# A change to a kernel

A Trainium2 kernel in Tile. Each change is traced through the code before it is run; then its result is given, and at the end why.

## The inputs

From the reference program:

~~~python
D_MODEL = 2048
BATCH = 1
SEQ = 512
DEPTH = 2
DEC_BATCH = 8
DEC_SEQ = 8
PAST_LEN = 4096
PAGE_SIZE = 128
D_MIX = D_MODEL
POOL_WIDTH = D_MIX // 2
POOL_WINDOWS = (2, 4, 8, 16)
POOL_GROUPS = len(POOL_WINDOWS)
POOL_GROUP_DIM = POOL_WIDTH // POOL_GROUPS
POOL_BUF = max(POOL_WINDOWS) - 1
RET_WIDTH = D_MIX - POOL_WIDTH
RET_HEADS = 4
RET_DK = RET_WIDTH // RET_HEADS
RET_DV = RET_WIDTH // RET_HEADS
RET_CHUNK = 128
ROPE_BASE = 10000.0
PLE_DIM = 256
EPS = 1e-6
SPLITS = (POOL_WIDTH, 2 * POOL_WIDTH, 2 * POOL_WIDTH + RET_HEADS * RET_DK,
          2 * POOL_WIDTH + 2 * RET_HEADS * RET_DK, 2 * POOL_WIDTH + 2 * RET_HEADS * RET_DK + RET_WIDTH)
IN_COLS = 2 * POOL_WIDTH + 2 * RET_HEADS * RET_DK + 2 * RET_WIDTH
kernel_name = "hybrid_pool_retention_decoder_step"
_drawn_inputs = setup_inputs
def setup_inputs(seed: int = 0) -> dict:
    key = jax.random.key(seed)
    ks = jax.random.split(key, 20)
    f32 = jnp.float32
    nrm = lambda k, shape, s: jax.random.normal(k, shape, f32) * s
    return {
        "x_prompt": nrm(ks[0], (BATCH, SEQ, D_MODEL), 1.0),
        "x_sample": nrm(ks[1], (DEC_BATCH, DEC_SEQ, D_MODEL), 1.0),
        "state_ret": nrm(ks[2], (DEPTH, DEC_BATCH, RET_HEADS, RET_DK, RET_DV), 0.5),
        "state_pool": nrm(ks[3], (DEPTH, DEC_BATCH, POOL_BUF, POOL_WIDTH), 1.0),
        "p_prompt": nrm(ks[4], (DEPTH, BATCH, SEQ, PLE_DIM), 1.0),
        "p_sample": nrm(ks[5], (DEPTH, DEC_BATCH, DEC_SEQ, PLE_DIM), 1.0),
        "w_in": nrm(ks[6], (DEPTH, D_MODEL, IN_COLS), D_MODEL ** -0.5),
        "w_pool": nrm(ks[7], (DEPTH, POOL_GROUPS, POOL_GROUP_DIM, POOL_GROUP_DIM), POOL_GROUP_DIM ** -0.5),
        "pool_scale": 1.0 + nrm(ks[8], (DEPTH, POOL_WIDTH), 0.02),
        "w_out": nrm(ks[9], (DEPTH, D_MIX, D_MODEL), D_MIX ** -0.5),
        "pre_g": 1.0 + nrm(ks[10], (DEPTH, D_MODEL), 0.02),
        "post_g": 1.0 + nrm(ks[11], (DEPTH, D_MODEL), 0.02),
        "w_ple": nrm(ks[12], (DEPTH, PLE_DIM, D_MODEL), PLE_DIM ** -0.5),
        "ple_g": 1.0 + nrm(ks[13], (DEPTH, D_MODEL), 0.02),
        "w_ple_gate": nrm(ks[14], (DEPTH, D_MODEL, D_MODEL), D_MODEL ** -0.5),
        "b_ple_gate": nrm(ks[15], (DEPTH, D_MODEL), 0.02),
    }
def setup_inputs(seed=0):
    import zlib
    import numpy as np
    out = dict(_drawn_inputs(seed))
    spreads = {}
    factors = {'pool_scale': 12.669, 'post_g': 7.836, 'ple_g': 15.225, 'b_ple_gate': 8.0}
    for name, (base, spread) in spreads.items():
        noise = np.random.default_rng([zlib.crc32(name.encode()), seed]).standard_normal(out[name].shape)
        drawn = base * np.exp(spread * noise) if base else spread * noise
        out[name] = __import__('jax').numpy.asarray(drawn.astype(out[name].dtype))
    for name, factor in factors.items():
        out[name] = (out[name] * factor).astype(out[name].dtype)
    return out
~~~

## The kernel

This version passes the check below.

~~~python
from contextlib import ExitStack
import concourse.bass as bass
import concourse.tile as tile
from concourse import mybir
from concourse._compat import with_exitstack
F32 = mybir.dt.float32
F32R = mybir.dt.float32r
I32 = mybir.dt.int32
AF = mybir.ActivationFunctionType
ALU = mybir.AluOpType
PSUM = bass.MemoryType.PSUM
P = 128
L = 2
KT = 16
NP = 512
NB = 8
NS = 8
NT = NP + NB * NS
HN = NT // 2
QN = NT // 4
NH = 4
DK = 256
WINDOWS = (2, 4, 8, 16)
BUF = 15
SEG = BUF + NS
EW = BUF + NP + NB * SEG
EPS = 1e-6
HB = 32
def half(ap, h):
    return ap[:, h * HN:(h + 1) * HN]
@with_exitstack
def decoder_kernel(ctx: ExitStack, tc: tile.TileContext, a, decay8):
    nc = tc.nc
    sb = ctx.enter_context(tc.tile_pool(name="sb", bufs=1))
    ps = ctx.enter_context(tc.tile_pool(name="ps", bufs=2, space=PSUM))
    BUFS = {"raw": 2, "wh": 5, "wl": 5, "S": 3, "long": 4, "tmp": 4, "d": 4, "part": 4, "x": 4, "u": 6, "g": 2, "smp": 2, "es": 2}
    def buf(tag, shape=(P, NT), dt=F32):
        return sb.tile(list(shape), dt, tag=tag, name=tag, bufs=BUFS.get(tag, 1))
    def slot(i, shape=(P, NT), dt=F32):
        return sb.tile(list(shape), dt, tag=f"m{i}", name=f"m{i}", bufs=1)
    class Ring:
        def __init__(self, first, n):
            self.first, self.n, self.i = first, n, 0
        def tile(self, shape=(P, NT), dt=F32):
            t = slot(self.first + self.i, shape, dt)
            self.i = (self.i + 1) % self.n
            return t
    def tmp():
        return buf("tmp")
    def load_const(name, shape):
        t = sb.tile(shape, F32, name="c_" + name)
        nc.sync.dma_start(out=t, in_=a[name])
        return t
    ones = sb.tile([P, 32], F32, name="ones")
    nc.vector.memset(ones, 1.0)
    pick = sb.tile([P, 4, P], F32, name="pick")
    nc.vector.memset(pick, 0.0)
    for q in range(4):
        nc.vector.memset(pick[32 * q:32 * q + 1, q], 1.0)
    own_rows = sb.tile([P, 4], F32, name="own_rows")
    nc.vector.memset(own_rows, 0.0)
    for r in range(4):
        nc.vector.memset(own_rows[32 * r:32 * r + 32, r:r + 1], 1.0)
    def dram(name, n=KT):
        return [tc.dram_tile([P, NT], F32, name=f"{name}{i}") for i in range(n)]
    x_dram, m_dram = dram("x"), [dram(f"m{l}") for l in range(L)]
    ple_dram = [dram(f"ple{l}") for l in range(L)]
    gate_dram = [dram(f"gate{l}") for l in range(L)]
    operand_dram = [[tc.dram_tile([P, NT], F32R, name=f"operand{l}_{i}") for i in range(28)] for l in range(L)]
    proj_dram = [dram(f"proj{l}", 48) for l in range(L)]
    def split(hi, lo, src, scale=None):
        if scale is None:
            nc.scalar.copy(hi, src)
            return nc.vector.tensor_tensor(out=lo, in0=src, in1=hi.bitcast(F32), op=ALU.subtract)
        else:
            nc.scalar.activation(hi, src, AF.Copy, scale=scale)
            return nc.vector.scalar_tensor_tensor(
                out=lo, in0=src, scalar=scale, in1=hi.bitcast(F32), op0=ALU.mult, op1=ALU.subtract
            )
    last_split = [None]
    def load_weights(src):
        raw = buf("raw", (P, 16, P))
        nc.sync.dma_start(out=raw, in_=src)
        return raw
    def split_part(src):
        hi = buf("wh", (P, 4, P), F32R)
        lo = buf("wl", (P, 4, P), F32R)
        last_split[0] = split(hi, lo, src)
        return hi, lo
    def split_weights(raw, first, n):
        parts = [split_part(raw[:, c:c + 4]) for c in range(first, first + n, 4)]
        return [(parts[k // 4][0][:, k % 4], parts[k // 4][1][:, k % 4]) for k in range(n)]
    def mm3(out, wh, wl, xh, xl, start, stop, **kw):
        nc.tensor.matmul(out, wh, xh, start=start, stop=False, **kw)
        nc.tensor.matmul(out, wh, xl, start=False, stop=False, **kw)
        nc.tensor.matmul(out, wl, xh, start=False, stop=stop, **kw)
    def acc_tile():
        return ps.tile([P, 512], F32, tag="acc", name="acc", bufs=4)
    def mix_tile():
        return ps.tile([P, 512], F32, tag="po", name="po", bufs=2)
    def bank(shape):
        return ps.tile(list(shape), F32, tag="pb", name="pb", bufs=2)
    def gemm(w, xs, new=acc_tile, by_half=False):
        acc = [new()[:, :HN] for _ in range(2)]
        n = len(w)
        for hs in ((0,), (1,)) if by_half else ((0, 1),):
            for i, ((wh, wl), (xh, xl)) in enumerate(zip(w, xs)):
                for passno, (u, v) in enumerate(((wh, xh), (wh, xl), (wl, xh))):
                    for h in hs:
                        nc.tensor.matmul(
                            acc[h], u, v[:, h * HN:(h + 1) * HN],
                            start=(i == 0 and passno == 0), stop=(i == n - 1 and passno == 2),
                        )
        return acc
    def operand_set():
        return {n: [] for n in ("b11", "b12", "t1", "t2", "t3", "t4", "b21", "b22", "src")}
    def order(ops):
        stack = ExitStack()
        for at in ("tail", "tail_act"):
            if at in ops:
                stack.enter_context(tc.issue_after(ops[at].ins))
        return stack
    def own_slots(j):
        return [(lambda dims, i=i: slot(i, dims, F32R)) for i in (j, 4 + 2 * j, 5 + 2 * j, 12 + 2 * j, 13 + 2 * j, 20 + 2 * j, 21 + 2 * j)]
    def early_slots(j):
        return [(lambda dims, i=i: slot(i, dims, F32R)) for i in (j, 16 + 2 * j, 17 + 2 * j, 12 + 2 * j, 13 + 2 * j, 20 + 2 * j, 21 + 2 * j)]
    def spare_slots(j):
        tags = 3 * ["part"] + 2 * ["g"] + ["mask", "long"] if j else ["part"] + 6 * ["u"]
        return [(lambda dims, tag=tag: buf(tag, dims, F32R)) for tag in tags]
    def blocks(xs, pairs=range(4), ops=None, slots=own_slots, plain=None, gain=lambda k: None):
        ops = operand_set() if ops is None else ops
        new, x1 = {}, {}
        for j in pairs:
            new[j] = iter(slots(j))
            with order(ops):
                x1[j] = xs(2 * j)
            o = next(new[j])((P, 2, HN))
            split(o[:, 0], o[:, 1], x1[j][:, :HN], gain(2 * j))
            ops["b11"].append((o[:, 0], o[:, 1]))
            if plain:
                o = buf(plain, (P, 2, HN), F32R)
                split(o[:, 0], o[:, 1], x1[j][:, HN:], gain(2 * j))
                ops["b12"].append((o[:, 0], o[:, 1]))
        for j in pairs:
            with order(ops):
                x2 = xs(2 * j + 1)
            hi, lo = next(new[j])((P, NT)), next(new[j])((P, NT))
            split(hi, lo, x2, gain(2 * j + 1))
            ops["b21"].append((hi[:, :HN], lo[:, :HN]))
            ops["b22"].append((hi[:, HN:], lo[:, HN:]))
            ops["src"].append((x1[j], x2, new[j]))
        return ops
    def block_sums(eng, x1, x2, t12, t34):
        b11, b12 = x1[:, :HN], x1[:, HN:]
        b21, b22 = x2[:, :HN], x2[:, HN:]
        eng.tensor_tensor(out=t12[:, :HN], in0=b12, in1=b11, op=ALU.subtract)
        eng.tensor_tensor(out=t12[:, HN:], in0=b22, in1=t12[:, :HN], op=ALU.subtract)
        eng.tensor_tensor(out=t34[:, :HN], in0=b22, in1=b12, op=ALU.subtract)
        return eng.tensor_tensor(out=t34[:, HN:], in0=b21, in1=t12[:, HN:], op=ALU.subtract)
    def sums_of_blocks(ops, pairs=range(4), tag="u", engines=None, sums=None):
        for j in pairs:
            x1, x2, new = ops["src"][j]
            eng = engines[j] if engines else nc.vector
            if sums:
                t12, t34 = sums(2 * j), sums(2 * j + 1)
            else:
                t12, t34 = (buf(tag) for _ in range(2))
                with order(ops):
                    last = block_sums(eng, x1, x2, t12, t34)
                if eng is nc.vector:
                    ops["tail"] = last
            for src, n1, n2 in ((t12, "t1", "t2"), (t34, "t3", "t4")):
                hi, lo = next(new)((P, NT)), next(new)((P, NT))
                split(hi, lo, src)
                ops[n1].append((hi[:, :HN], lo[:, :HN]))
                ops[n2].append((hi[:, HN:], lo[:, HN:]))
        return ops
    def operands(xs, pairs=range(4), ops=None, tag="u", slots=own_slots):
        ops = operand_set() if ops is None else ops
        for j in pairs:
            blocks(xs, [j], ops, slots)
            sums_of_blocks(ops, [j], tag)
        return ops
    def plain_unit(raw, ops, d0, d1):
        for d, quads in ((d0, (0, 1)), (d1, (2, 3))):
            acc = [acc_tile()[:, :HN] for _ in range(2)]
            for i, quad in enumerate(quads):
                wh, wl = split_part(raw[:, 4 * quad:4 * quad + 4])
                if quad == 1:
                    ops["tail"] = last_split[0]
                for j in range(4):
                    xs = [ops[n][j] for n in (("b11", "b12") if i == 0 else ("b21", "b22"))]
                    for passno in range(3):
                        w = wl if passno == 2 else wh
                        for h in range(2):
                            nc.tensor.matmul(
                                acc[h], w[:, j], xs[h][passno == 1],
                                start=(i == 0 and j == 0 and passno == 0), stop=(i == 1 and j == 3 and passno == 2),
                            )
            for h in range(2):
                ops["tail_act"] = nc.scalar.copy(half(d, h), acc[h])
            yield
    def unit(raw, ops, d0, d1, first, eng):
        a11, a12, a21, a22 = (raw[:, 4 * i:4 * i + 4] for i in range(4))
        def combine(x, y, op, eng):
            s = buf("S", (P, 4, P))
            eng.tensor_tensor(out=s, in0=x, in1=y, op=op)
            return s
        def product(out, w, xs, start):
            wh, wl = split_part(w)
            for j, (xh, xl) in enumerate(xs):
                mm3(out, wh[:, j], wl[:, j], xh, xl, start and j == 0, j == 3, skip_group_check=True)
        def put(dst, src):
            if first:
                ops["tail_act"] = nc.scalar.copy(dst, src)
            else:
                nc.vector.tensor_tensor(out=dst, in0=dst, in1=src, op=ALU.add)
        def add(dst, src):
            return nc.vector.tensor_tensor(out=dst, in0=dst, in1=src, op=ALU.add)
        p, q = acc_tile()[:, :HN], acc_tile()[:, :HN]
        c11, c12, c21, c22 = d0[:, :HN], d0[:, HN:], d1[:, :HN], d1[:, HN:]
        s1 = combine(a21, a22, ALU.add, eng)
        product(p, a11, ops["b11"], True)
        put(c11, p)
        yield
        product(q, s1, ops["t1"], True)
        s2 = combine(s1, a11, ALU.subtract, nc.vector)
        s4 = combine(a12, s2, ALU.subtract, nc.vector)
        product(p, s2, ops["t2"], False)
        put(c12, p)
        s3 = combine(a11, a21, ALU.subtract, nc.vector)
        r = bank((P, HN))
        product(r, a12, ops["b21"], True)
        add(c11, r)
        product(p, s3, ops["t3"], False)
        put(c22, p)
        add(c22, q)
        yield
        product(p, a22, ops["t4"], False)
        put(c21, p)
        product(q, s4, ops["b22"], False)
        ops["tail"] = add(c12, q)
    def run_units(units):
        prev = None
        for u in units:
            next(u)
            if prev:
                next(prev, None)
            next(u)
            prev = u
        next(prev, None)
    def token_sums(sums, src, start, stop):
        for q in range(4):
            nc.tensor.matmul(sums[32 * q:32 * q + 32], ones, src[:, q * QN:(q + 1) * QN], start=start, stop=stop)
    def together(sums, srcs, start, stop):
        for i, src in enumerate(srcs):
            for q in range(4):
                mm = nc.tensor.matmul(
                    sums[32 * q:32 * q + 32], ones, src[:, q * QN:(q + 1) * QN],
                    start=start and i == 0, stop=stop and i == len(srcs) - 1,
                )
                if q == i == 0:
                    after_all(mm, [last_square[0]])
    def rsqrt(out, srcs, n, sums=None):
        if sums is None:
            sums = mix_tile()[:, :QN]
            for i, src in enumerate(srcs):
                token_sums(sums, src, i == 0, i == len(srcs) - 1)
        v, t, r = (w[:, i * QN:(i + 1) * QN] for w in (tmp(),) for i in range(3))
        nc.vector.tensor_scalar(v, sums, 1.0 / n, EPS, op0=ALU.mult, op1=ALU.add)
        nc.vector.tensor_scalar(r.bitcast(I32), v.bitcast(I32), 1, None, op0=ALU.logical_shift_right)
        nc.vector.tensor_scalar(r.bitcast(I32), r.bitcast(I32), -1.0, float(0x5F3759DF), op0=ALU.mult, op1=ALU.add)
        for _ in range(3):
            nc.vector.scalar_tensor_tensor(out=t, in0=r, scalar=-0.5, in1=r, op0=ALU.mult, op1=ALU.mult)
            nc.vector.tensor_tensor(out=t, in0=t, in1=v, op=ALU.mult)
            nc.vector.scalar_tensor_tensor(out=r, in0=t, scalar=1.5, in1=r, op0=ALU.add, op1=ALU.mult)
        for h in range(2):
            rows = mix_tile()[:, :HN]
            for q in (2 * h, 2 * h + 1):
                nc.tensor.matmul(rows[:, (q % 2) * QN:(q % 2 + 1) * QN], pick[:, q], r, start=True, stop=True)
            nc.scalar.copy(half(out, h), rows)
    last_square = [None]
    def after_all(ins, others):
        for other in others:
            tc.add_manual_dep(
                ins.ins, other.ins.name, mybir.DependencyInfo(mybir.DependencyClass.Sync, mybir.DependencyReason.DATA),
                reason="one burst",
            )
    def square(out, src):
        if isinstance(src, list):
            for h in range(2):
                last_square[0] = nc.scalar.activation(half(out, h), src[h], AF.Square)
        else:
            nc.scalar.activation(out, src, AF.Square)
    def square_into(acc, src, first):
        if first:
            square(acc, src)
        else:
            sq = tmp()
            square(sq, src)
            nc.vector.tensor_tensor(out=acc, in0=acc, in1=sq, op=ALU.add)
    warm = buf("mask", (P, 2, P))
    nc.gpsimd.memset(warm, 0.0)
    idle = bank((P, P))
    for _ in range(12):
        nc.tensor.matmul(idle, warm[:, 0], warm[:, 1], start=True, stop=True)
    vec = {"pre_g": sb.tile([P, L, KT], F32, name="c_pre_g")}
    nc.scalar.dma_start(out=vec["pre_g"], in_=a["pre_g"])
    consts = {}
    def load_tables():
        for n in ("post_g", "ple_g", "b_gate"):
            vec[n] = load_const(n, [P, L, KT])
        vec["pool_scale"] = load_const("pool_scale", [P, L, 8])
        consts["ident"] = load_const("ident", [P, P])
        consts["kdec"] = load_const("kdec", [P, NH, 4])
        consts["qdec_s"] = load_const("qdec_s", [P, NH, NS])
        consts["kdec_s"] = load_const("kdec_s", [P, NH, NS])
        consts["mask_s"] = load_const("mask_s", [P, NH, 64])
        consts["invcnt"] = load_const("invcnt", [P, 4, 16])
    def retention_state(l, h, s0_ring, qrep, kst, vst, po_s):
        for bg in range(2):
            s0s, loads = [], []
            for r in range(4):
                s0 = buf("x", (P, 2, DK)) if bg else s0_ring.tile((P, 2, DK))
                loads.append(nc.sync.dma_start(out=s0, in_=a["state_ret"][l, 4 * bg + r, h].rearrange("(t p) e -> p t e", p=P)))
                s0s.append(s0)
            for dt in range(2):
                for r in range(4):
                    b = 4 * bg + r
                    mm = nc.tensor.matmul(
                        po_s[32 * r:32 * r + 32, bg], qrep[:, dt, b * 32:b * 32 + 32], s0s[r][:, dt],
                        start=(dt == 0), stop=(dt == 1),
                    )
                    if dt == 0 and r == 0:
                        after_all(mm, loads)
            for r2 in range(2):
                kz = buf("u", (P, 2, DK), F32R)
                for i in range(2):
                    r = 2 * r2 + i
                    nc.scalar.activation(kz[:, i], kst[:, bg].bitcast(F32), AF.Copy, scale=own_rows[:, r:r + 1])
                for i in range(2):
                    r = 2 * r2 + i
                    s0 = s0s[r]
                    sp = bank((P, 2, DK))
                    for dt in range(2):
                        nc.tensor.matmul(sp[:, dt], kz[:, i, dt * P:(dt + 1) * P], vst[:, bg], start=True, stop=True)
                    nc.vector.scalar_tensor_tensor(out=s0, in0=s0, scalar=decay8[h], in1=sp, op0=ALU.mult, op1=ALU.add)
                    nc.sync.dma_start(out=a["new_ret_s"][l, 4 * bg + r, h].rearrange("(t p) e -> p t e", p=P), in_=s0)
    pairs = []
    for h in range(NH):
        pairs += [8 + h, 12 + h, 16 + h, 20 + h]
    groups = (3, 2, 1, 0)
    for g in groups:
        pairs += [g, 4 + g]
    def in_first(l, raws, ops):
        ss = buf("long") if l == 0 else stats["ss"]
        if l == 0:
            x, key = {}, ("in1", pairs[0])
            raws[key] = buf("raw", (P, 16, P))
            for quad, ks in enumerate(((0,), (2, 4, 6), (1,), (3, 5, 7))):
                if quad < 2:
                    cols = slice(4 * quad, 4 * quad + 4)
                    nc.sync.dma_start(out=raws[key][:, cols], in_=a["w_in1"][l, pairs[0], :, cols])
                for k in ks:
                    x[k] = buf("x" if len(x) < 4 else "part")
                    nc.sync.dma_start(out=x[k], in_=a["x"][:, k])
            nc.sync.dma_start(out=raws[key][:, 8:], in_=a["w_in1"][l, pairs[0], :, 8:])
        def gain(k):
            return vec["pre_g"][:, l, k:k + 1]
        FIRST = 8
        r2 = []
        def rest(k):
            if l == 0:
                t = buf("x")
                nc.sync.dma_start(out=t, in_=a["x"][:, k])
                square_into(ss, t, k == 0)
            t = buf("x")
            nc.sync.dma_start(out=t, in_=a["x"][:, k + 8] if l == 0 else x_dram[k + 8])
            if l == 0:
                square_into(ss, t, False)
            hi, lo = (slot(28 + 2 * k + i, (P, NT), F32R) for i in range(2))
            split(hi, lo, t, scale=vec["pre_g"][:, l, k + 8:k + 9])
            r2.append((hi, lo))
        def tables():
            rB = buf("long")
            rsqrt(rB, [ss], KT * P)
            cos, sin = buf("long"), buf("long")
            nc.sync.dma_start(out=cos, in_=a["cos"])
            nc.sync.dma_start(out=sin, in_=a["sin"])
            nc.vector.tensor_tensor(out=cos, in0=cos, in1=rB, op=ALU.mult)
            nc.vector.tensor_tensor(out=sin, in0=sin, in1=rB, op=ALU.mult)
            return r2, rB, cos, sin
        if ops is None:
            ops = blocks(lambda k: x[k], plain="tmp", gain=gain)
        out = []
        n_plain = 2 if l == 0 else 1
        keys = [("in1", p) for p in pairs] + [("in2", p) for p in pairs[:2]]
        def step(i, pr):
            fetch(l, raws, keys[i:i + 2])
            d = buf("d"), buf("d")
            if i < n_plain:
                yield from plain_unit(raws.pop(("in1", pr)), ops, d[0], d[1])
            else:
                if i == n_plain:
                    if l == 0:
                        for k in range(8):
                            nc.vector.tensor_scalar(x[k], x[k], gain(k), None, op0=ALU.mult)
                    sums_of_blocks(ops, range(2 * l, 4), engines=(nc.vector, nc.vector, nc.gpsimd, nc.gpsimd))
                yield from unit(raws.pop(("in1", pr)), ops, d[0], d[1], True, nc.vector if i >= 6 else nc.gpsimd)
            fetch(l, raws, keys[i + 2:i + 3])
            for c in range(2):
                nc.sync.dma_start(out=proj_dram[l][2 * pr + c], in_=d[c])
            if i == 3 and l == 0:
                load_tables()
            with order(ops):
                if FIRST <= i < FIRST + 8:
                    rest(i - FIRST)
                if i == FIRST + 8:
                    out.append(tables())
        run_units(step(i, pr) for i, pr in enumerate(pairs))
        return out[0]
    def fetch(l, raws, keys):
        for key in keys:
            if key not in raws:
                src = {"in1": "w_in1", "in2": "w_in2", "out": "w_out", "gate1": "w_gate1", "gate2": "w_gate2"}[key[0]]
                ap = a[src][l]
                for i in key[1:]:
                    ap = ap[i]
                raws[key] = load_weights(ap)
    def in_phase(l, raws, r2, rB, cos, sin):
        b_ring, st_ring, rot_ring, s0_ring = Ring(0, 12), Ring(12, 4), Ring(16, 8), Ring(24, 4)
        def columns(pr):
            keys = [("in2", p) for p in pairs] + [("out", 0, 0), ("out", 0, 1)]
            i = keys.index(("in2", pr))
            raw = raws.pop(("in2", pr))
            for c in range(2):
                t = buf("part")
                nc.sync.dma_start(out=t, in_=proj_dram[l][2 * pr + c])
                w = split_weights(raw, 8 * c, 8)
                if c == 1:
                    fetch(l, raws, keys[i + 1:i + 3])
                acc = gemm(w, r2)
                for h in range(2):
                    nc.vector.tensor_tensor(out=half(t, h), in0=acc[h], in1=half(t, h), op=ALU.add)
                yield t
        def rotary(pr):
            x = [rot_ring.tile() for _ in range(2)]
            u = [buf("d") for _ in range(2)]
            for i, t in enumerate(columns(pr)):
                nc.vector.tensor_tensor(out=x[i], in0=t, in1=cos, op=ALU.mult)
                nc.vector.tensor_tensor(out=u[i], in0=t, in1=sin, op=ALU.mult)
            nc.vector.tensor_tensor(out=x[0], in0=x[0], in1=u[1], op=ALU.subtract)
            nc.vector.tensor_tensor(out=x[1], in0=x[1], in1=u[0], op=ALU.add)
            return x
        def silu_gates(pr):
            for t in columns(pr):
                g = buf("g")
                nc.vector.tensor_tensor(out=g, in0=t, in1=rB, op=ALU.mult)
                nc.scalar.activation(g, g, AF.Silu)
                yield g
        def split_prompt(x):
            out = []
            for t in x:
                hi, lo = b_ring.tile((P, NP), F32R), b_ring.tile((P, NP), F32R)
                split(hi, lo, t[:, :NP])
                out.append((hi, lo))
            return out
        def by_batch(t):
            return t.rearrange("p d (b t) -> p (d b) t", t=NS)
        def sample_part(x, name, h):
            t = buf("smp", (P, 2, 64))
            for d in range(2):
                nc.vector.tensor_tensor(
                    out=t[:, d].rearrange("p (b t) -> p b t", t=NS), in0=x[d][:, NP:].rearrange("p (b t) -> p b t", t=NS),
                    in1=consts[name][:, h].unsqueeze(1).broadcast_to([P, NB, NS]), op=ALU.mult,
                )
            return t
        def sample_rows(t, hi_at):
            hi = buf("smph", (P, 2, 64), F32R)
            st = buf("u", (P, 2, 256))
            rep = st.rearrange("p d (b r t) -> p (d b) r t", r=4, t=NS)
            top, low = (slice(0, 2), slice(2, 4)) if hi_at == (0, 1) else (slice(0, 4, 2), slice(1, 4, 2))
            both = [P, 16, 2, NS]
            nc.scalar.copy(hi, t)
            hb = by_batch(hi.bitcast(F32)).unsqueeze(2).broadcast_to(both)
            nc.scalar.copy(rep[:, :, top], hb)
            nc.vector.tensor_tensor(out=rep[:, :, low], in0=by_batch(t).unsqueeze(2).broadcast_to(both), in1=hb, op=ALU.subtract)
            tp = bank((P, 2, DK))
            for bg in range(2):
                for dt in range(2):
                    nc.tensor.transpose(tp[:, bg, dt * P:(dt + 1) * P], st[:, dt, bg * P:(bg + 1) * P], consts["ident"])
            out = buf("u", (P, 2, DK), F32R)
            nc.scalar.copy(out, tp)
            return out
        def token_major(x, scale=None):
            out = []
            for j2 in range(2):
                tp = bank((P, 2, DK))
                for j in range(2):
                    for dt in range(2):
                        c = (2 * j2 + j) * P
                        nc.tensor.transpose(tp[:, j, dt * P:(dt + 1) * P], x[dt][:, c:c + P], consts["ident"])
                hi, lo = b_ring.tile((P, 2, DK), F32R), b_ring.tile((P, 2, DK), F32R)
                if scale is None:
                    split(hi, lo, tp)
                else:
                    for j in range(2):
                        jj = 2 * j2 + j
                        split(hi[:, j], lo[:, j], tp[:, j], scale=scale[:, jj:jj + 1])
                out += [(hi[:, j], lo[:, j]) for j in range(2)]
            return out
        def head(h):
            ident = consts["ident"]
            mask = buf("mask", (P, 640))
            nc.sync.dma_start(out=mask, in_=a["mask_p"][:, h])
            q = rotary(8 + h)
            qs = split_prompt(q)
            qd = sample_part(q, "qdec_s", h)
            qrep = buf("u", (P, 2, 256))
            nc.scalar.copy(
                qrep.rearrange("p d (b r t) -> p (d b) r t", r=4, t=NS),
                by_batch(qd).unsqueeze(2).broadcast_to([P, 16, 4, NS]),
            )
            k = rotary(12 + h)
            ks = split_prompt(k)
            kst = sample_rows(sample_part(k, "kdec_s", h), (0, 2))
            v = [rot_ring.tile() for _ in range(2)]
            for i, t in enumerate(columns(16 + h)):
                nc.vector.tensor_tensor(out=v[i], in0=t, in1=rB, op=ALU.mult)
            vt = token_major(v)
            vc = buf("smp", (P, 2, 64))
            for e in range(2):
                nc.scalar.copy(vc[:, e], v[e][:, NP:])
            vst = sample_rows(vc, (0, 1))
            tp = bank((P, 512))
            for dt in range(2):
                nc.tensor.transpose(tp[:, dt * P:(dt + 1) * P], v[dt][:, NT - P:], ident)
            vs = buf("vs", (P, DK))
            nc.scalar.copy(vs, tp[:, :DK])
            po = [mix_tile() for _ in range(2)]
            for j in range(4):
                c0 = min(j, 2) * P
                n = NP - c0
                sp = bank((P, 512))
                for dt in range(2):
                    mm3(sp[:, :n], ks[dt][0][:, j * P:(j + 1) * P], ks[dt][1][:, j * P:(j + 1) * P],
                        qs[dt][0][:, c0:], qs[dt][1][:, c0:], dt == 0, dt == 1)
                m0 = c0 - j * P + P
                sm = tmp()
                nc.vector.tensor_tensor(out=sm[:, :n], in0=sp[:, :n], in1=mask[:, m0:m0 + n], op=ALU.mult)
                sth, stl = st_ring.tile((P, NP), F32R), st_ring.tile((P, NP), F32R)
                split(sth[:, :n], stl[:, :n], sm[:, :n])
                for e in range(2):
                    mm3(po[e][:, c0:], vt[j][0][:, e * P:(e + 1) * P], vt[j][1][:, e * P:(e + 1) * P],
                        sth[:, :n], stl[:, :n], j == 0, j == 3)
            o = [rot_ring.tile() for _ in range(2)]
            for e in range(2):
                nc.scalar.copy(o[e][:, :NP], po[e])
            pss = bank((P, 512))
            for dt in range(2):
                nc.tensor.matmul(pss[:, :64], k[dt][:, NT - P:], q[dt][:, NP:], start=(dt == 0), stop=(dt == 1))
            sts = buf("sts", (P, 64))
            nc.vector.tensor_tensor(out=sts, in0=pss[:, :64], in1=consts["mask_s"][:, h], op=ALU.mult)
            pot = bank((P, 2, 64))
            for e in range(2):
                nc.tensor.matmul(pot[:, e], vs[:, e * P:(e + 1) * P], sts, start=True, stop=True)
            for e in range(2):
                nc.scalar.copy(o[e][:, NP:], pot[:, e])
            po_s = mix_tile().rearrange("p (g e) -> p g e", g=2)
            retention_state(l, h, s0_ring, qrep, kst, vst, po_s)
            osb = buf("u", (P, 2, DK))
            nc.scalar.copy(osb, po_s)
            pot = bank((P, 2, 2, P))
            for e in range(2):
                for bg in range(2):
                    nc.tensor.transpose(pot[:, e, bg], osb[:, bg, e * P:(e + 1) * P], ident)
            for e in range(2):
                os = o[e][:, NP:].rearrange("p (b t) -> p b t", t=NS)
                new = pot[:, e].rearrange("p g (b r t) -> p (g b) r t", r=4, t=NS)[:, :, 0]
                nc.vector.tensor_tensor(out=os, in0=os, in1=new, op=ALU.add)
            sq, sq2 = tmp(), tmp()
            nc.scalar.activation(sq, o[0], AF.Square)
            nc.scalar.activation(sq2, o[1], AF.Square)
            ro = tmp()
            rsqrt(ro, [sq, sq2], DK)
            for e in range(2):
                nc.vector.tensor_tensor(out=o[e], in0=o[e], in1=ro, op=ALU.mult)
            kt = token_major(k, scale=consts["kdec"][:, h])
            sf = bank((P, 2, DK))
            for dt in range(2):
                for j in range(4):
                    mm3(sf[:, dt], kt[j][0][:, dt * P:(dt + 1) * P], kt[j][1][:, dt * P:(dt + 1) * P],
                        vt[j][0], vt[j][1], j == 0, j == 3)
            so = s0_ring.tile((P, 2, DK))
            nc.scalar.copy(so, sf)
            nc.sync.dma_start(out=a["new_ret_p"][l, h].rearrange("(t p) e -> p t e", p=P), in_=so)
            for i, g in enumerate(silu_gates(20 + h)):
                nc.vector.tensor_tensor(out=o[i], in0=o[i], in1=g, op=ALU.mult)
            sums = [tmp() for _ in range(2)]
            block_sums(nc.vector, *o, *sums)
            both = buf("x", (P, 2, HN), F32R)
            split(both[:, 0], both[:, 1], o[0][:, :HN])
            nc.gpsimd.dma_start(out=operand_dram[l][7 * h], in_=both.rearrange("p a n -> p (a n)"))
            for i, src in enumerate([o[1]] + sums):
                parts = [buf("x", (P, NT), F32R) for _ in range(2)]
                split(*parts, src)
                for k, part in enumerate(parts):
                    nc.gpsimd.dma_start(out=operand_dram[l][7 * h + 1 + 2 * i + k], in_=part)
        def load_operands(j, ops):
            new = own_slots(j)
            tiles = []
            for i in range(7):
                t = new[i]((P, NT))
                nc.gpsimd.dma_start(out=t, in_=operand_dram[l][7 * j + i])
                tiles.append(t)
            ops["b11"].append((tiles[0][:, :HN], tiles[0][:, HN:]))
            for i, names in enumerate((("b21", "b22"), ("t1", "t2"), ("t3", "t4"))):
                hi, lo = tiles[1 + 2 * i:3 + 2 * i]
                for h, name in enumerate(names):
                    ops[name].append((half(hi, h), half(lo, h)))
        def pool_group(g):
            w = WINDOWS[g]
            npool = buf("np", (P, 2, 9, BUF))
            wraw = buf("u", (P, 2, DK))
            nc.sync.dma_start(out=wraw, in_=a["w_pool"][l, g])
            es = buf("u", (P, 2, 16 + NB * SEG))
            nc.vector.memset(es[:, :, :16], 0.0)
            nc.sync.dma_start(out=es[:, :, 16:], in_=a["state_pool"][l, :, 2 * g:2 * g + 2])
            wh, wl = buf("u", (P, 2, DK), F32R), buf("u", (P, 2, DK), F32R)
            split(wh, wl, wraw)
            xs = []
            for i, t in enumerate(columns(g)):
                e = buf("d", (P, 16 + NP))
                nc.vector.memset(e[:, :16], 0.0)
                nc.vector.tensor_tensor(out=e[:, 16:], in0=t[:, :NP], in1=rB[:, :NP], op=ALU.mult)
                seg = es[:, i, 16:].rearrange("p (b s) -> p b s", s=SEG)
                nc.vector.tensor_tensor(
                    out=seg[:, :, BUF:], in0=t[:, NP:].rearrange("p (b s) -> p b s", s=NS),
                    in1=rB[:, NP:].rearrange("p (b s) -> p b s", s=NS), op=ALU.mult,
                )
                nc.scalar.copy(npool[:, i, 0], e[:, NP + 1:])
                nc.scalar.copy(npool[:, i, 1:], seg[:, :, NS:])
                s, ss = tmp(), buf("es", (P, NB, SEG))
                for out, src, n in ((s[:, :NP], e, NP), (ss.rearrange("p b s -> p (b s)"), es[:, i], NB * SEG)):
                    nc.vector.tensor_tensor_scan(out, src[:, 16:], src[:, 16 - w:16 - w + n], 0.0, ALU.add, ALU.subtract)
                p = tmp()
                nc.vector.tensor_tensor(out=p[:, :16], in0=s[:, :16], in1=consts["invcnt"][:, g], op=ALU.mult)
                nc.vector.tensor_tensor(out=p[:, :16], in0=p[:, :16], in1=e[:, 16:32], op=ALU.subtract)
                nc.vector.scalar_tensor_tensor(
                    out=p[:, 16:NP], in0=s[:, 16:NP], scalar=1.0 / w, in1=e[:, 32:], op0=ALU.mult, op1=ALU.subtract
                )
                nc.vector.scalar_tensor_tensor(
                    out=p[:, NP:].rearrange("p (b s) -> p b s", s=NS), in0=ss[:, :, BUF:], scalar=1.0 / w,
                    in1=seg[:, :, BUF:], op0=ALU.mult, op1=ALU.subtract,
                )
                hi, lo = buf("u", (P, NT), F32R), buf("u", (P, NT), F32R)
                split(hi, lo, p)
                xs.append((hi, lo))
            nc.sync.dma_start(out=a["new_pool"][l, :, 2 * g:2 * g + 2], in_=npool)
            for c, gate in enumerate(silu_gates(4 + g)):
                acc = gemm([(wh[:, i, c * P:(c + 1) * P], wl[:, i, c * P:(c + 1) * P]) for i in range(2)], xs, mix_tile)
                kt = 2 * g + c
                y = buf("d")
                for i in range(2):
                    nc.vector.scalar_tensor_tensor(
                        out=half(y, i), in0=acc[i], scalar=vec["pool_scale"][:, l, kt:kt + 1], in1=half(gate, i),
                        op0=ALU.mult, op1=ALU.mult,
                    )
                nc.sync.dma_start(out=m_dram[l][kt], in_=y)
        for h in range(NH):
            head(h)
        out_ops = operand_set()
        for j, g in enumerate(groups):
            pool_group(g)
            load_operands(j, out_ops)
        return out_ops
    def loader(tiles):
        def xs(k):
            t = buf("x")
            nc.sync.dma_start(out=t, in_=tiles[k])
            return t
        return xs
    def out_phase(l, raws, ops_out):
        mo = [None] * KT
        ssm = buf("long")
        keys = [("out", g, p) for g in range(2) for p in range(8)]
        ops = {0: ops_out, 1: operand_set()}
        def out_step(n, g, p):
            cts = (2 * p, 2 * p + 1)
            fetch(l, raws, keys[n:n + 2])
            if g == 0:
                for ct in cts:
                    mo[ct] = slot(28 + ct)
            yield from unit(raws.pop(keys[n]), ops[g], mo[cts[0]], mo[cts[1]], g == 0, nc.gpsimd)
            fetch(l, raws, keys[n + 2:n + 3])
            if g == 0 and 1 <= p < 5:
                j = p - 1
                with order(ops[0]):
                    operands(loader(m_dram[l]), [j], ops[1], tag="d", slots=spare_slots if j < 2 else early_slots)
            if g:
                for ct in cts:
                    if ct < KT - 2:
                        square_into(ssm, mo[ct], ct == 0)
        run_units(out_step(n, *key[1:]) for n, key in enumerate(keys))
        rM = buf("long")
        last = [tmp() for _ in range(2)]
        for i, t in enumerate(last):
            square(t, mo[KT - 2 + i])
        rsqrt(rM, [ssm] + last, KT * P)
        pp = []
        for k in range(2):
            t = buf("x")
            nc.sync.dma_start(out=t, in_=a["p"][l, :, k])
            hi, lo = buf("d", (P, NT), F32R), buf("d", (P, NT), F32R)
            split(hi, lo, t)
            pp.append((hi, lo))
        sums = mix_tile()[:, :QN]
        squares = []
        for c8 in range(2):
            raw = load_weights(a["w_ple"][l, :, c8 * 8:(c8 + 1) * 8].rearrange("p c k n -> p (c k) n"))
            w = split_weights(raw, 0, 16)
            for c in range(8):
                ct = c8 * 8 + c
                acc = gemm(w[2 * c:2 * c + 2], pp)
                t, sq = buf("part"), buf(("tmp", "tmp", "tmp", "tmp", "g", "g", "u", "u")[ct % 8])
                for i in range(2):
                    nc.scalar.copy(half(t, i), acc[i])
                nc.gpsimd.dma_start(out=ple_dram[l][ct], in_=t)
                last_square[0] = nc.scalar.activation(sq, t, AF.Square)
                squares.append(sq)
                if len(squares) == 4:
                    together(sums, squares, ct == 3, ct == KT - 1)
                    squares = []
        def residual(first):
            def xs(k):
                kt = first + k
                m = mo[kt]
                xr = buf("x")
                nc.sync.dma_start(out=xr, in_=a["x"][:, kt] if l == 0 else x_dram[kt])
                nc.vector.scalar_tensor_tensor(
                    out=m, in0=m, scalar=vec["post_g"][:, l, kt:kt + 1], in1=rM, op0=ALU.mult, op1=ALU.mult
                )
                nc.vector.tensor_tensor(out=m, in0=m, in1=xr, op=ALU.add)
                return m
            return xs
        if l < L - 1:
            stats["ss"] = buf("long")
        rP = buf("long")
        def load_embedding(ct):
            pl = buf("x")
            nc.sync.dma_start(out=pl, in_=ple_dram[l][ct])
            return pl
        def gated(ct, t, acc, by_half):
            if ct + 2 < KT:
                pls.append(load_embedding(ct + 2))
            pl = pls[ct]
            nc.vector.scalar_tensor_tensor(
                out=pl, in0=pl, scalar=vec["ple_g"][:, l, ct:ct + 1], in1=rP, op0=ALU.mult, op1=ALU.mult
            )
            for hs in ((0,), (1,)) if by_half else ((0, 1),):
                cols = slice(hs[0] * HN, (hs[-1] + 1) * HN)
                for h in hs:
                    nc.vector.tensor_tensor(out=half(t, h), in0=acc[h], in1=half(t, h), op=ALU.add)
                gate, pc, mc = t[:, cols], pl[:, cols], mo[ct][:, cols]
                nc.scalar.activation(gate, gate, AF.Sigmoid, bias=vec["b_gate"][:, l, ct:ct + 1])
                nc.vector.tensor_tensor(out=pc, in0=pc, in1=gate, op=ALU.mult)
                nc.vector.tensor_tensor(out=mc, in0=mc, in1=pc, op=ALU.add)
                if l == L - 1:
                    nc.sync.dma_start(out=a["y"][:, ct, cols], in_=mc)
            if l < L - 1:
                nc.sync.dma_start(out=x_dram[ct], in_=mo[ct])
                square_into(stats["ss"], mo[ct], ct == 0)
        keys = [("gate1", p) for p in range(8)] + [("gate2", p) for p in range(8)]
        if l < L - 1:
            keys += [("in1", p) for p in pairs[:2]]
        def fetch_gate(n, m):
            for i in range(n, min(m, len(keys))):
                fetch(l if i < 16 else l + 1, raws, keys[i:i + 1])
        gate_ops = blocks(residual(0), plain="u")
        def gate_step(p):
            fetch_gate(p, p + 2)
            d = [buf("d") for _ in range(2)]
            if p < 2:
                yield from plain_unit(raws.pop(("gate1", p)), gate_ops, d[0], d[1])
            else:
                if p == 2:
                    sums_of_blocks(gate_ops, tag="tmp")
                yield from unit(raws.pop(("gate1", p)), gate_ops, d[0], d[1], True, nc.vector if p >= 4 else nc.gpsimd)
            fetch_gate(p + 2, p + 3)
            for c in range(2):
                nc.sync.dma_start(out=gate_dram[l][2 * p + c], in_=d[c])
            if p == 0:
                rsqrt(rP, None, KT * P, sums)
            if p < 4:
                hi, lo = (buf("u" if p < 3 else "g", (P, NT), F32R) for _ in range(2))
            else:
                hi, lo = (slot(m, (P, NT), F32R) for m in ((16, 17), (18, 19), (24, 25), (26, 27))[p - 4])
            with order(gate_ops):
                split(hi, lo, x2(p))
            g2.append((hi, lo))
        x2, g2 = residual(8), []
        run_units(gate_step(p) for p in range(8))
        def next_xs(k):
            nc.scalar.activation(mo[k], mo[k], AF.Copy, scale=vec["pre_g"][:, l + 1, k:k + 1])
            return mo[k]
        next_ops = operand_set() if l < L - 1 else None
        pls = [load_embedding(ct) for ct in range(2)]
        for p in range(8):
            raw = raws.pop(("gate2", p))
            for c in range(2):
                ct = 2 * p + c
                t = buf("part")
                nc.sync.dma_start(out=t, in_=gate_dram[l][ct])
                w = split_weights(raw, 8 * c, 8)
                if c == 1:
                    fetch_gate(p + 9, p + 11)
                by_half = l == L - 1 and ct == KT - 1
                gated(ct, t, gemm(w, g2, by_half=by_half), by_half)
            if l < L - 1 and p >= 4:
                blocks(next_xs, [p - 4], next_ops, plain="d")
                if 5 <= p < 7:
                    sums_of_blocks(next_ops, [p - 5], tag="x")
        return next_ops
    stats = {}
    raws = {}
    ops = None
    for l in range(L):
        state = in_first(l, raws, ops)
        ops = in_phase(l, raws, *state)
        ops = out_phase(l, raws, ops)
def _tables(np):
    f = np.float32
    half = DK // 2
    inv = (10000.0 ** (-(np.arange(half, dtype=f) / f(half))).astype(np.float64)).astype(f)
    pos = np.concatenate([np.arange(NP), 4096 + np.tile(np.arange(NS), NB)]).astype(f)
    ang = (inv[:, None] * pos[None, :]).astype(np.float64)
    lg = np.log(f(1.0) - f(2.0) ** (f(-5.0) - np.arange(NH, dtype=f))).astype(np.float64)
    sc = DK ** -0.5
    p = np.arange(P)
    d = (np.arange(640) - P)[None, :] - p[:, None]
    mask = np.where(d[:, None] >= 0, np.exp(np.maximum(d, 0)[:, None] * lg[None, :, None]) * sc, 0.0)
    tok = np.arange(64)
    t, b = tok % NS, tok // NS
    ds = t[None, :] - t[:, None]
    ok = (b[None, :] == b[:, None]) & (ds >= 0)
    mask_s = np.where(ok[:, None], np.exp(np.maximum(ds, 0)[:, None] * lg[None, :, None]) * sc, 0.0)
    kdec = np.exp((NP - 1 - (p[:, None, None] + P * np.arange(4)[None, None, :])) * lg[None, :, None]) * sc
    ones = np.ones((P, 1, 1))
    qdec_s = ones * np.exp((t[:NS] + 1)[None, :] * lg[:, None])[None]
    kdec_s = ones * (np.exp((NS - 1 - t[:NS])[None, :] * lg[:, None]) * sc)[None]
    w = np.array(WINDOWS)
    invcnt = ones * (1.0 / np.minimum(np.arange(16)[None, :] + 1, w[:, None]))[None]
    tables = {
        "cos": np.cos(ang), "sin": np.sin(ang), "ident": np.eye(P),
        "kdec": kdec, "qdec_s": qdec_s, "kdec_s": kdec_s,
        "mask_s": np.concatenate([np.zeros_like(mask_s), mask_s]), "mask_p": mask, "invcnt": invcnt,
    }
    return {k: np.ascontiguousarray(v.astype(f)) for k, v in tables.items()}, [float(np.exp(NS * g)) for g in lg]
def kernel(x_prompt, x_sample, state_ret, state_pool, p_prompt, p_sample, w_in, w_pool, pool_scale, w_out,
           pre_g, post_g, w_ple, ple_g, w_ple_gate, b_ple_gate):
    import numpy as np
    import concourse.bacc as bacc
    from concourse.bass_utils import run_bass_kernel_spmd
    def cols(w):
        l, k, c = w.shape
        return np.asarray(w).reshape(l, k // P, P, c // P, P).transpose(0, 3, 2, 1, 4)
    def strassen(w):
        l, k, c = w.shape
        w = np.asarray(w).reshape(l, k // (8 * P), 4, 2, P, c // (2 * P), 2, P)
        return w.transpose(0, 1, 5, 4, 6, 3, 2, 7).reshape(l, k // (8 * P), c // (2 * P), P, 16, P)
    def second_half(w):
        l, k, c = w.shape
        w = np.asarray(w).reshape(l, 2, 8, P, c // (2 * P), 2, P)[:, 1]
        return w.transpose(0, 3, 2, 4, 1, 5).reshape(l, c // (2 * P), P, 16, P)
    def per_channel(v):
        return np.asarray(v).reshape(L, -1, P).transpose(2, 0, 1)
    arrays, decay8 = _tables(np)
    x = np.concatenate([np.asarray(x_prompt).reshape(NP, -1), np.asarray(x_sample).reshape(NB * NS, -1)])
    p = np.concatenate([np.asarray(p_prompt).reshape(L, NP, -1), np.asarray(p_sample).reshape(L, NB * NS, -1)], axis=1)
    sp = np.asarray(state_pool).reshape(L, NB, BUF, 8, P).transpose(0, 4, 3, 1, 2)
    sp = np.concatenate([sp, np.zeros(sp.shape[:-1] + (NS,), sp.dtype)], axis=-1)
    arrays.update(
        x=x.T.reshape(KT, P, NT).transpose(1, 0, 2),
        p=p.transpose(0, 2, 1).reshape(L, 2, P, NT).transpose(0, 2, 1, 3),
        state_ret=np.asarray(state_ret),
        state_pool=sp.reshape(L, P, 8, NB * SEG),
        w_in1=strassen(w_in)[:, 0],
        w_in2=second_half(w_in),
        w_out=strassen(w_out)[:, ::-1], w_gate1=strassen(w_ple_gate)[:, 0], w_gate2=second_half(w_ple_gate),
        w_ple=cols(w_ple).transpose(0, 2, 1, 3, 4),
        w_pool=np.asarray(w_pool).reshape(L, 4, 2, P, DK).transpose(0, 1, 3, 2, 4),
        pre_g=per_channel(pre_g), post_g=per_channel(post_g), ple_g=per_channel(ple_g),
        b_gate=per_channel(b_ple_gate), pool_scale=per_channel(pool_scale),
    )
    arrays = {k: np.ascontiguousarray(v) for k, v in arrays.items()}
    outs = {
        "y": (P, KT, NT), "new_ret_p": (L, NH, DK, DK), "new_ret_s": (L, NB, NH, DK, DK), "new_pool": (L, P, 8, 9, BUF),
    }
    nc = bacc.Bacc("TRN2", target_bir_lowering=False, num_devices=1, dynamic_dma_scratch_size=1024)
    aps = {k: nc.dram_tensor("in_" + k, v.shape, mybir.dt.from_np(v.dtype), kind="ExternalInput").ap() for k, v in arrays.items()}
    aps.update({k: nc.dram_tensor("out_" + k, s, F32, kind="ExternalOutput").ap() for k, s in outs.items()})
    with tile.TileContext(nc, schedule_with_timeline_sim=True) as tc:
        decoder_kernel(tc, aps, decay8)
    r = run_bass_kernel_spmd(nc, [{"in_" + k: v for k, v in arrays.items()}], core_ids=[0]).results[0]
    y = np.asarray(r["out_y"]).transpose(2, 1, 0).reshape(NT, KT * P)
    pool = np.asarray(r["out_new_pool"]).transpose(0, 3, 4, 2, 1).reshape(L, 9, BUF, 8 * P)
    return (
        np.ascontiguousarray(y[:NP]).reshape(1, NP, KT * P),
        np.ascontiguousarray(y[NP:]).reshape(NB, NS, KT * P),
        np.asarray(r["out_new_ret_p"]).reshape(L, 1, NH, DK, DK),
        np.ascontiguousarray(pool[:, :1]),
        np.asarray(r["out_new_ret_s"]),
        np.ascontiguousarray(pool[:, 1:]),
    )
~~~

## The check

Each version is built for the chip and then run in the instruction-level simulator with its race detector on. The run must end, and the outputs must be finite and agree with the reference within bounds. A version can fail by a data race, a semaphore race, a deadlock, NaN or inf, wrong values, a read of memory that it has not written, or a refusal by the build. The simulator fills memory that was never written with NaN and refuses most reads of bytes that still belong to an earlier tile. Tile gives a tile its slot at its first write; tiles of one tag take their slots in the order in which the code first writes them, while other ready work may be reordered; a deadlock over slots is found when the kernel is built. The race detector takes semaphore waits and drains, with what follows from them, as order. Queue order serves between TensorE's matmuls and transposes, except in the row-tile case below; on another engine it does not order a compute instruction's write after an earlier compute instruction's read, whatever the distance. It also counts as data races, when nothing orders them, two engines on one PSUM bank and 32-partition quadrant, reads included; two matmuls from different row tiles of one tiling mode into one bank and quadrant; and two Pool instructions in which different Q7 cores both read or both write the same 16 partitions, the cores being counted from each operand's start partition. A wait on an engine's compute instruction covers its earlier compute instructions. Most reads of SBUF or PSUM bytes last written under another tensor's name are refused, padding included.

## Change 1, to the kernel above

~~~diff
--- before.py
+++ after.py
@@ -538,21 +538,47 @@
             vs = buf("vs", (P, DK))
             nc.scalar.copy(vs, tp[:, :DK])
             po = [mix_tile() for _ in range(2)]
+            n = 2 * P
             for j in range(4):
-                c0 = min(j, 2) * P
-                n = NP - c0
+                c0 = j // 2 * n
+                cols = slice(c0, c0 + n)
                 sp = bank((P, 512))
                 for dt in range(2):
                     mm3(sp[:, :n], ks[dt][0][:, j * P:(j + 1) * P], ks[dt][1][:, j * P:(j + 1) * P],
-                        qs[dt][0][:, c0:], qs[dt][1][:, c0:], dt == 0, dt == 1)
+                        qs[dt][0][:, cols], qs[dt][1][:, cols], dt == 0, dt == 1)
                 m0 = c0 - j * P + P
                 sm = tmp()
                 nc.vector.tensor_tensor(out=sm[:, :n], in0=sp[:, :n], in1=mask[:, m0:m0 + n], op=ALU.mult)
                 sth, stl = st_ring.tile((P, NP), F32R), st_ring.tile((P, NP), F32R)
                 split(sth[:, :n], stl[:, :n], sm[:, :n])
                 for e in range(2):
-                    mm3(po[e][:, c0:], vt[j][0][:, e * P:(e + 1) * P], vt[j][1][:, e * P:(e + 1) * P],
-                        sth[:, :n], stl[:, :n], j == 0, j == 3)
+                    mm3(po[e][:, cols], vt[j][0][:, e * P:(e + 1) * P], vt[j][1][:, e * P:(e + 1) * P],
+                        sth[:, :n], stl[:, :n], j % 2 == 0, j == 1, skip_group_check=True)
+            kt = token_major(k, scale=consts["kdec"][:, h])
+            def state_of(js):
+                sf = bank((P, 2, DK))
+                for dt in range(2):
+                    for j in js:
+                        mm3(sf[:, dt], kt[j][0][:, dt * P:(dt + 1) * P], kt[j][1][:, dt * P:(dt + 1) * P],
+                            vt[j][0], vt[j][1], j == js[0], j == js[-1])
+                return sf
+            so = s0_ring.tile((P, 2, DK))
+            nc.scalar.copy(so, state_of((0, 1)))
+            s1h, s1l = (st_ring.tile((P, 2, DK), F32R) for _ in range(2))
+            split(s1h, s1l, so)
+            qb = []
+            for dt in range(2):
+                t = tmp()[:, :n]
+                nc.vector.tensor_tensor(out=t, in0=q[dt][:, n:NP], in1=mask[:, 3 * P:], op=ALU.mult)
+                both = st_ring.tile((P, 2, n), F32R)
+                split(both[:, 0], both[:, 1], t)
+                qb.append((both[:, 0], both[:, 1]))
+            for e in range(2):
+                for dt in range(2):
+                    mm3(po[e][:, n:], s1h[:, dt, e * P:(e + 1) * P], s1l[:, dt, e * P:(e + 1) * P], *qb[dt],
+                        False, dt == 1, skip_group_check=True)
+            nc.vector.tensor_tensor(out=so, in0=so, in1=state_of((2, 3)), op=ALU.add)
+            nc.sync.dma_start(out=a["new_ret_p"][l, h].rearrange("(t p) e -> p t e", p=P), in_=so)
             o = [rot_ring.tile() for _ in range(2)]
             for e in range(2):
                 nc.scalar.copy(o[e][:, :NP], po[e])
@@ -585,15 +611,6 @@
             rsqrt(ro, [sq, sq2], DK)
             for e in range(2):
                 nc.vector.tensor_tensor(out=o[e], in0=o[e], in1=ro, op=ALU.mult)
-            kt = token_major(k, scale=consts["kdec"][:, h])
-            sf = bank((P, 2, DK))
-            for dt in range(2):
-                for j in range(4):
-                    mm3(sf[:, dt], kt[j][0][:, dt * P:(dt + 1) * P], kt[j][1][:, dt * P:(dt + 1) * P],
-                        vt[j][0], vt[j][1], j == 0, j == 3)
-            so = s0_ring.tile((P, 2, DK))
-            nc.scalar.copy(so, sf)
-            nc.sync.dma_start(out=a["new_ret_p"][l, h].rearrange("(t p) e -> p t e", p=P), in_=so)
             for i, g in enumerate(silu_gates(20 + h)):
                 nc.vector.tensor_tensor(out=o[i], in0=o[i], in1=g, op=ALU.mult)
             sums = [tmp() for _ in range(2)]
@@ -839,6 +856,7 @@
     p = np.arange(P)
     d = (np.arange(640) - P)[None, :] - p[:, None]
     mask = np.where(d[:, None] >= 0, np.exp(np.maximum(d, 0)[:, None] * lg[None, :, None]) * sc, 0.0)
+    mask[:, :, 3 * P:] = np.exp((np.arange(2 * P, NP) - (NP - 1))[None, None, :] * lg[None, :, None])
     tok = np.arange(64)
     t, b = tok % NS, tok // NS
     ds = t[None, :] - t[:, None]
~~~

### Trace

1. The diff by hunk.
 - Hunk 1, key loop: `n = 2 * P`, `c0 = j // 2 * n`, `cols`. It changes the query range of the scores in `sp` (tag pb), of `sm`, of `sth/stl` (st_ring, m12..m15) and of `po[e]` (tag po). The start/stop flags become `j % 2 == 0` and `j == 1`, with `skip_group_check`.
 - Hunk 1, added code: `kt` is built earlier. `state_of` runs twice on tag pb. `so` comes from s0_ring (m24..m27). `s1h/s1l` and two `both` tiles come from st_ring. Two `tmp` tiles are used. Twelve matmuls accumulate into `po[e][:, n:]`, and then come the add into `so` and its store.
 - Hunk 2: the old `kt`/`sf`/`so` block is removed.
 - Hunk 3: host table `mask[:, :, 3P:]` is overwritten.

2. Score indices. For j=0: c0=0, m0=128, mask columns 128..383. For j=1: c0=0, m0=0, columns 0..255. For j=2: c0=256, m0=128. For j=3: c0=256, m0=256-384+128=0. With d=(m-128)-p, j=1 and query c gives c-128-p, the true distance. For j=3 and query 256+c the distance is 256+c-384-p, which matches. Does any trip read the overwritten columns 384..639? The greatest end is 128+256=384, so none does. Keys 2 and 3 see only queries 256..511, which is causal. Keys 0 and 1 no longer reach queries 256..511 directly, so the state must supply them.

3. Does the state term equal what was dropped? `kdec` at position s is exp((511-s)·lg)·sc, and the new table is exp((i-511)·lg) for i=256..511. The product is exp((i-s)·lg)·sc, the old mask value, with `sc` exactly once. Overflow: at h=0, lg≈-0.0317, so the factor at i=256 is exp(8.1)≈3300, while `kdec` at s=255 is about 3e-4·sc. All are ordinary fp32 values, and relative rounding is carried by the hi/lo pairs. The assignment broadcasts (1,4,256) into (128,4,256); the shapes agree.

4. Matmul orientation. `state_of` gives rows d and columns e: kt is [token, d] as the stationary operand and vt is [token, e] as the moving one. `s1h[:, dt, e*P:(e+1)*P]` is [d, e] stationary and `qb[dt]` is [d, 256 tokens] moving. The output is [e, token], the layout of `po[e]`. Both dt are summed, and `*qb[dt]` fills xh and xl, then False and `dt == 1` fill start and stop. Correct.

5. PSUM bits, tile `po[e]`, one 2 KiB bank. At j=0 start is True over columns 0..255, and j=1 adds. At j=2 start is True over 256..511. Does that spoil columns 0..255? The Trainium skill's PSUM page states that a starting matmul clears the bank's bits but not data, and a later non-starting matmul overwrites where bits are clear. No matmul writes columns 0..255 after j=1, so their finished sums stay. j=3 and all the `qb` passes write columns 256..511 with start False, where j=2 set the bits on all 128 partitions, so they add. Matmuls to other banks in between leave these bits alone. The 512 columns are all written before `nc.scalar.copy(o[e][:, :NP], po[e])`.

6. `state_of` bank: (P,2,256) fp32 is 2048 bytes. The dt=0 group closes before the dt=1 group starts, so clearing is harmless in the same way. Two pb slots exist; each `sf` is released by the ACT copy or by the DVE add. Nothing but the PE touches `po` while it is open, so no second engine meets its bank; the closing ACT copy depends on the last matmul.

7. b_ring, 12 slots: q uses 0..3, k uses 4..7, vt uses 8..11, kt uses 0..3 again. Are qs tiles still needed? `qs` is last read in the j=3 scores, which precede `token_major(k...)`, and the sample scores read `q[dt]` itself. `vt` in 8..11 is last read by `state_of((2, 3))`. The next head begins at index 4, over ks, which is dead by then. Slot release orders the rest.

8. st_ring, 4 slots: j=0 takes 12,13; j=1 takes 14,15; j=2 takes 12,13; j=3 takes 14,15; s1h,s1l take 12,13; the two `both` take 14,15. That is 12 tiles per head, so the index returns to 0. Each `both` is 2·256 fp32, the size of (P,NP). The earlier readers are the `po` matmuls of j=2 and j=3, issued before and not dependent on the new tiles, so no cycle.

9. s0_ring: at h=0 `so` takes 24, then retention loads take 25,26,27,24. Could the fourth load hang, given `after_all(mm, loads)` makes the first matmul wait on all four? It waits for the release of `so`, which needs the ACT and DVE accesses and the store to `new_ret_p`. None of those depends on retention. At h=1 `so` takes 25, then 26,27,24,25. Prior holders are states whose stores come earlier in code order. First writes per tag follow that order, so no cycle.

10. Same-bytes hazard: `so` is written by ACT, read by ACT and DVE in `split`, then rewritten by the DVE add. Is the DVE read ordered before the DVE write? If the PE keeps code order, the po matmuls wait on `s1l`, and the add waits on a later PE matmul. If the second `state_of` is moved ahead, that chain goes away, but Tile records the write-after-read on `so` as a dependency and emits the wait. The `new_ret_p` store reads `so` after the add by the same tracking.

11. Operands. `t = tmp()[:, :n]` is 256 columns; `q[dt][:, n:NP]` is 256; `mask[:, 3*P:]` is 640-384=256. All are SBUF fp32 on DVE from partition 0. The add has one PSUM input. The f32r operands are written as F32R by ACT and DVE through `split`. `tmp` has four rotating slots and at most two are held here. `q` in rot_ring (8 tiles: q, k, v, o) stays live to the sample scores. `mask` is filled by its DMA in full before use, and its last reader moves only a little later.

12. Names and removed block: `n`, `cols`, `t`, `both` are local to `head`; `k` is reused as an integer only in the final split loop, after the moved `token_major`. Nothing later reads `sf`, and `kt` has no other reader. No tag is added and none gets a larger tile, so the space sum stands.

13. Weighing. The riskiest access is the late accumulation into `po[e][:, n:]` after the second start in that bank; `j % 2 == 0` sets those columns' bits and only them are extended. The decay algebra closes in step 3, the ring slots in steps 7 to 9. No fault remains on the printed lines; the forecast is a pass, with the remaining doubt in builder scheduling.

Verdict before the run: it passes the check (chance of passing: 91 in 100).

### Result

The version passed the check. It also gave the right result on a Trainium2 chip.

## Why change 1 passed

A near version deadlocked:

~~~text
DeadlockException: Deadlock detected!
Tile m26_5467 (needed by I-5468, InstDMACopy from kernel.py::325) is waiting for a slot of tag 'm26' (without tag= or offset=, a tile's tag is its name) of pool 'sb' (bufs=1); all of that tag's slots are held by m26_4528.
Tile m27_5469 (needed by I-5470, InstDMACopy from kernel.py::325) is waiting for a slot of tag 'm27' (without tag= or offset=, a tile's tag is its name) of pool 'sb' (bufs=1); all of that tag's slots are held by m27_4530.
[cut]
~~~

From that version to this one:

~~~diff
--- before.py
+++ after.py
@@ -578,4 +578,6 @@
                     mm3(po[e][:, n:], s1h[:, dt, e * P:(e + 1) * P], s1l[:, dt, e * P:(e + 1) * P], *qb[dt],
                         False, dt == 1, skip_group_check=True)
+            nc.vector.tensor_tensor(out=so, in0=so, in1=state_of((2, 3)), op=ALU.add)
+            nc.sync.dma_start(out=a["new_ret_p"][l, h].rearrange("(t p) e -> p t e", p=P), in_=so)
             o = [rot_ring.tile() for _ in range(2)]
             for e in range(2):
@@ -610,6 +612,4 @@
             for e in range(2):
                 nc.vector.tensor_tensor(out=o[e], in0=o[e], in1=ro, op=ALU.mult)
-            nc.vector.tensor_tensor(out=so, in0=so, in1=state_of((2, 3)), op=ALU.add)
-            nc.sync.dma_start(out=a["new_ret_p"][l, h].rearrange("(t p) e -> p t e", p=P), in_=so)
             for i, g in enumerate(silu_gates(20 + h)):
                 nc.vector.tensor_tensor(out=o[i], in0=o[i], in1=g, op=ALU.mult)
~~~

The weak point is `so = s0_ring.tile((P, 2, DK))`, now taken before `retention_state`. The `m` tags have `bufs=1`, and the ring has four slots, m24 to m27. In head 0 `so` takes m24, and the four bg=0 loads take m25, m26, m27 and then m24 again. `after_all(mm, loads)` makes the first retention matmul wait for all four loads, so `so` must be released without needing retention.

This version releases it: the add of `state_of((2, 3))` and the store to `new_ret_p` stand before `retention_state`, and they need `kt`, `vt`, `so` and a bank of tag `pb` that comes ahead of the retention banks.

The near version put both lines after the `ro` multiply, whose input `o` includes the retention result. The bank for `state_of((2, 3))` then came behind the retention banks of tag `pb`, which has two slots. The fourth load waits for `so`, the retention matmul for that load, and the add and store wait behind retention.

The message shows m26_5467 and m27_5469 waiting for m26_4528 and m27_4530. Likely these are head 1's first two loads behind head 0's unreleased ones; the m24 part is not printed.

The deciding rule, that a tile waits until its tag's slot is released, comes from the message; the ring order comes from the code.

The trace in hindsight. The forecast was right. Step 9 decided it: it counted `so` in m24 and the loads in m25, m26, m27, m24, asked whether the fourth load could hang, and closed on the add and store needing nothing from retention. That is the cycle the near version hit.

One count is false. Step 11 says of `tmp` that "at most two are held here". The `sm` tiles share that tag, and those of j=2 and j=3 may still be live beside the two `t` tiles, so the code's cap is the four slots.

Step 5's late accumulation, called the riskiest access in step 13, agrees with the PSUM page of the Trainium skill; the simulator and chip results support it. The builder-scheduling doubt of step 13 is settled for this build.

To carry over. When a tile from a single-slot ring is taken earlier, count the ring forward to the next user of that slot, and check that the tile's last access depends on nothing that waits for that user, shared PSUM tag order included.
